# A change to a kernel

A Trainium2 kernel in raw Bass. Each change is traced through the code before it is run; then its result is given, and at the end why.

## The inputs

From the reference program:

~~~python
D_MODEL = 1024
BATCH = 1
SEQ = 128
DEPTH = 4
DEC_BATCH = 1
DEC_SEQ = 256
PAST_LEN = 128
GRID_W = 64
N_MIXERS = 4
Q_BLOCK = 128
RMS_EPS = 1e-6
ROPE_THETA = 10000.0
NEG_INF = -1e30
D_FF = 2816
FFN_RES = 0.5
N_MOD = 9
HEAD_DIM = 64
A_HEADS = 16
A_KV_HEADS = 4
A_WINDOW = 128
B_HEADS = 16
B_KV_HEADS = 4
C_HEADS = 16
C_Q_RANK = 384
C_KV_RANK = 256
C_NOPE = 64
C_ROPE = 32
C_V = 64
C_QK = C_NOPE + C_ROPE
D_HEADS = 16
NA_ROWS = 8
NA_COLS = 16
NA_QCOLS = 16
NA_KCOLS = 2 * NA_COLS
N_A = (DEPTH + 3) // 4
N_B = (DEPTH + 2) // 4
N_C = (DEPTH + 1) // 4
N_D = DEPTH // 4
kernel_name = 'hybrid_diffusion_interleaved_step'
~~~

The reference program's inputs, by name, type and shape:

~~~text
x_prompt: float32 [1, 128, 1024]
x_sample: float32 [1, 256, 1024]
cache_a_k: float32 [1, 1, 128, 4, 64]
cache_a_v: float32 [1, 1, 128, 4, 64]
cache_b_k: float32 [1, 1, 128, 4, 64]
cache_b_v: float32 [1, 1, 128, 4, 64]
cache_c_kv: float32 [1, 1, 128, 256]
cache_c_krope: float32 [1, 1, 128, 32]
cache_d_k: float32 [1, 1, 128, 16, 64]
cache_d_v: float32 [1, 1, 128, 16, 64]
c: float32 [1, 1024]
c_ctx: float32 [1024]
mod_w: float32 [4, 1024, 9216]
mod_b: float32 [4, 9216]
norm_ff1: float32 [4, 1024]
norm_mix: float32 [4, 1024]
norm_ff2: float32 [4, 1024]
ff1_w_gu: float32 [4, 1024, 5632]
ff1_w_down: float32 [4, 2816, 1024]
ff2_w_gu: float32 [4, 1024, 5632]
ff2_w_down: float32 [4, 2816, 1024]
a_w_qkv: float32 [1, 1024, 1536]
a_q_norm: float32 [1, 64]
a_k_norm: float32 [1, 64]
a_sink: float32 [1, 16]
a_w_o: float32 [1, 1024, 1024]
b_w_qkv: float32 [1, 1024, 1536]
b_q_norm: float32 [1, 64]
b_k_norm: float32 [1, 64]
b_w_o: float32 [1, 1024, 1024]
c_w_down: float32 [1, 1024, 672]
c_q_lnorm: float32 [1, 384]
c_kv_lnorm: float32 [1, 256]
c_w_uq: float32 [1, 384, 1536]
c_w_ukv: float32 [1, 256, 2048]
c_q_norm: float32 [1, 96]
c_k_norm: float32 [1, 96]
c_w_o: float32 [1, 1024, 1024]
d_w_qkv: float32 [1, 1024, 3072]
d_q_norm: float32 [1, 64]
d_k_norm: float32 [1, 64]
d_rpb: float32 [1, 16, 15, 31]
d_w_o: float32 [1, 1024, 1024]
~~~

## The kernel

This version passes the check below. Parts that the changes do not touch are left out, as marked.

~~~python
from contextlib import ExitStack
import numpy as np
import concourse.bass as bass
from concourse import mybir
ALU = mybir.AluOpType
ACT = mybir.ActivationFunctionType
AX = mybir.AxisListType
F32 = mybir.dt.float32
F32R = mybir.dt.float32r
P = 128
D = 1024
KD = D // P
N_CTX = 128
N_LAT = 256
N_TOK = N_CTX + N_LAT
TT = N_TOK // P
# ... lines 17 to 23 left out
HD = 64
# ... lines 25 to 29 left out
C_Q_RANK, C_KV_RANK, C_ROPE, C_NOPE = 384, 256, 32, 64
# ... lines 31 to 49 left out
C_BANKS = ((0, 1, 2), (3, 4, 5))
# ... lines 51 to 66 left out
B_S = (0, 2)
B_PT = (4, 5)
B_O = 6
B_P = 7
PAIRS = HEADS // 2
OWN_PAIRS = {"A": 8, "B": 8, "C": 4, "D": 8}
BATCHES = 2 * PAIRS
GROUPS = {"A": 4, "B": 4, "C": 8, "D": 8}
HPG = {"A": 4, "B": 4, "C": 2, "D": 2}
KVPG = {"A": 1, "B": 1, "C": 2, "D": 2}
# ... lines 77 to 80 left out
def chunk_base():
    per = {"F": GU_STEPS + DN_STEPS, "A": 4 + WO_STEPS, "B": 4 + WO_STEPS,
# ... lines 83 to 107 left out
def proj_bank(kind, g, t):
    if kind == "C" and g == 2:
        return (B_P, B_O)[t % 2]
    if t == 1 and (g == 2 or kind == "D" and g == 3):
        return B_O
    return (t, (B_PT[1], B_O, B_PT[0], B_P)[t] if kind == "C" else (B_P, B_O, B_WARM)[t % 3], B_P)[min(g, 2)]
def per_pair(kind):
    return HPG[kind] // 2
SPREAD = (((0, 0, 6, True),), ((0, 6, KD, False), (1, 0, 4, True)),
          ((1, 4, KD, False), (2, 0, 2, True)), ((2, 2, KD, True),))
def fills(kind, b):
    g, i = divmod(b, 2 * per_pair(kind))
    if b >= BATCHES or g + 2 >= GROUPS[kind]:
# ... lines 121 to 125 left out
def chunks_split(kind, b):
    g, i = divmod(b, 2 * per_pair(kind))
    if b >= BATCHES or i != (3 if per_pair(kind) == 2 else 0):
# ... lines 129 to 142 left out
class Count:
    def __init__(self, sem, start=0):
        self.sem, self.n, self.at = sem, start, {}
    def mark(self, key, times=1):
        self.at[key] = self.n
        self.n += times
    def after(self, key, i=0):
        return self.at[key] + i + 1
class Chain:
    def __init__(self, eng, s):
        self.eng, self.sem, self.base, self.per, self.i, self.local = eng, s, 0, 0, None, 0
# ... lines 154 to 156 left out
    def link(self, ins):
        ins.then_inc(self.sem, 1)
        self.local += 1
        self.eng.wait_ge(self.sem, self.value())
# ... lines 161 to 165 left out
def qkt_types(kind, p):
    if kind in "AB":
# ... lines 168 to 171 left out
def build(nc, a, out):
    with ExitStack() as ctx:
        def sb(name, shape, dt=F32):
            return ctx.enter_context(nc.sbuf_tensor(name, shape, dt))[:]
        def sem(name):
            return ctx.enter_context(nc.semaphore(name))
        ps = ctx.enter_context(nc.psum_tensor("ps", [P, 8, 512], F32))[:]
        x = sb("x", [P, KD, N_TOK])
        h_room = [sb(f"h_{what}", [P, KD * N_ROW + ROOM_LO], F32R) for what in ("hi", "lo")]
# ... lines 181 to 187 left out
        ident = sb("ident", [P, P])
        ones = sb("ones", [P, P])
# ... lines 190 to 215 left out
        boot_rows_ready = sem("boot_rows_ready")
        boot_turned = sem("boot_turned")
        mod_in = sem("mod_in")
        slab_used = sem("slab_used")
        act_ready = Count(sem("act_ready"), 2)
        x_updated = Count(sem("x_updated"), 2)
        sq_ready = Count(sem("sq_ready"))
        ssq_ready = Count(sem("ssq_ready"), 1)
        silu_ready = Count(sem("silu_ready"))
        act_hi_ready = Count(sem("act_hi_ready"))
        prod_ready = Count(sem("prod_ready"))
        a_ready = Count(sem("a_ready"))
        u_ready = Count(sem("u_ready"), 2)
        rbc_ready = Count(sem("rbc_ready"))
        shift_hi_ready = Count(sem("shift_hi_ready"))
        stats_made = Count(sem("stats_made"))
        ms_ready = Count(sem("ms_ready"))
        rstd_ready = Count(sem("rstd_ready"))
        rbc_made = Count(sem("rbc_made"))
        xr_ready = Count(sem("xr_ready"))
        h_hi_ready = Count(sem("h_hi_ready"))
        h_ready = Count(sem("h_ready"))
        proj_made = Count(sem("proj_made"))
# ... lines 239 to 244 stand in the diff
        qn_ready = Count(sem("qn_ready"))
        qkt_made = Count(sem("qkt_made"))
        qkt_ready = Count(sem("qkt_ready"))
        s_made = Count(sem("s_made"))
        max_ready = Count(sem("max_ready"))
        sink_shifted = Count(sem("sink_shifted"))
        exp_ready = Count(sem("exp_ready"))
        p_scaled = Count(sem("p_scaled"))
        pt_made = Count(sem("pt_made"))
        pt_ready = Count(sem("pt_ready"))
        o_made = Count(sem("o_made"))
        ot_hi_ready = Count(sem("ot_hi_ready"))
        ot_ready = Count(sem("ot_ready"))
        wo_half = Count(sem("wo_half"))
        c_raw_ready = sem("c_raw_ready")
        c_kv_made = sem("c_kv_made")
        c_q_made = sem("c_q_made")
        c_q_sq_ready = sem("c_q_sq_ready")
        c_q_ms_ready = Count(sem("c_q_ms_ready"))
        c_q_rs_ready = Count(sem("c_q_rs_ready"))
        c_rstd_ready = Count(sem("c_rstd_ready"))
        c_norm_ready = Count(sem("c_norm_ready"))
        c_t_made = sem("c_t_made")
# ... lines 268 to 277 left out
        sq_ready.mark(-1, KD)
        ssq_ready.mark(-1, KD)
        for s in range(N_STAGE):
            kind = stage_kind(s)
            n_chunks = CB[s + 1] - CB[s]
            w_split_hi.mark(s, n_chunks)
            w_split_lo.mark(s, n_chunks)
            w_used.mark(s, n_chunks)
            if kind == "F":
                for c in (act_ready, a_ready, u_ready, silu_ready, act_hi_ready, prod_ready):
                    c.mark(s, GU_STEPS)
                rbc_ready.mark(s)
                shift_hi_ready.mark(s)
            else:
                if kind == "C":
                    for key in ("q ms", "q", "kv ms", "kr", "kv"):
                        c_norm_ready.mark(key)
                    for c in (c_rstd_ready, c_q_ms_ready, c_q_rs_ready):
                        c.mark("q ms")
                    c_rstd_ready.mark("kv ms")
                    for g in range(GROUPS[kind]):
                        kr_scaled.mark((s, g))
                        c_rotated.mark((s, g))
                if kind in "AB":
                    gains_made.mark(s)
                for g in range(GROUPS[kind]):
                    proj_made.mark((s, g), proj_tiles(kind) - 1)
                    raw_ready.mark((s, g), proj_tiles(kind))
# ... lines 306 to 311 stand in the diff
                for p in range(PAIRS):
                    types = len(qkt_types(kind, p))
                    qkt_made.mark((s, p), types)
                    qkt_ready.mark((s, p), types)
                    for i in range(2):
                        for c in (s_made, max_ready, sink_shifted, exp_ready, p_scaled, o_made):
                            if c is not sink_shifted or kind == "A":
                                c.mark((s, p, i))
                        pt_made.mark((s, p, i), 2)
                        pt_ready.mark((s, p, i), 2)
                    ot_hi_ready.mark((s, p))
                    ot_ready.mark((s, p))
                wo_half.mark(s, WO_STEPS)
                for g in range(GROUPS[kind]):
                    n_kv += 32 if kind != "C" or g == 0 else 0
                    kv_sent[s, g] = n_kv
            kv_sent[s] = n_kv
            for c in (x_updated, sq_ready):
                c.mark(s, KD)
            ssq_ready.mark(s, KD if stage_kind(s + 1) == "F" else KD - 1)
            for c in (ms_ready, rstd_ready, rbc_made, stats_made):
                c.mark(s)
            for c in (xr_ready, h_hi_ready, h_ready):
                if kind != "F":
                    c.mark(s, 2 * KD)
                elif c is not xr_ready:
                    c.mark(s, KD)
        tiles = {}
        for kind in "FABCD":
            with ExitStack() as own:
                def part(name, shape, dt=F32):
                    return own.enter_context(nc.sbuf_tensor(f"{kind}_{name}", shape, dt))[:]
                v = tiles[kind] = {}
                if kind == "F":
# ... lines 346 to 348 left out
                    v["act"] = [part(f"act_{what}", [P, KF * N_TOK + 120], F32R) for what in ("hi", "lo")]
# ... lines 350 to 353 left out
                nh = HPG[kind] + KVPG[kind]
# ... lines 355 to 359 left out
                if kind == "C":
                    v["qraw"] = [part(f"qraw{i}", [P, TT, 2, C_QK]) for i in range(2)]
                    v["kraw"] = [part(f"kraw{i}", [P, 4, 2, C_NOPE]) for i in range(2)]
                    v["qn"] = part("qn", [P, 4, 4, C_QK])
# ... lines 364 to 399 left out
                else:
                    v["raw"] = [part(f"raw{i}", [P, TT, QKV_W]) for i in range(4)]
                    v["nrm"] = part("nrm", [P, TT, nh * HD])
                    v["qn"] = part("qn", [P, TT, (HPG[kind] + 2) * HD])
                    v["g"] = part("g", [P, nh * HD])
                    v["qt"] = rbc[:, 0:N_TOK].unsqueeze(1)
                    v["kt"] = part("kt", [P, 1, N_TOK])
                    v["ck"] = part("ck", [P, KV_HEADS if kind in "AB" else HEADS // 2, N_PAST])
                    v["cv"] = part("cv", [P, (KV_HEADS if kind in "AB" else HEADS) * HD])
# ... lines 409 to 411 left out
                    if kind in "AB":
                        v["rope"] = part("rope", [P, 2, nh * HD])
                        v["cos"] = part("cos", [P, 2, HD])
                        v["sin"] = part("sin", [P, 2, HD])
                        v["cg"] = part("cg", [P, 2, nh * HD])
                        v["sg"] = part("sg", [P, 2, nh * HD])
                    if kind == "A":
# ... lines 419 to 442 left out
        mixer_loads = {
            "A": ["g", "cos", "sin", "mask", "sink", "ck", "cv"],
# ... lines 445 to 449 left out
        for kind in "ABCD":
# ... lines 451 to 453 left out
        scale_of = {"A": HD ** -0.5, "B": HD ** -0.5, "C": C_QK ** -0.5, "D": HD ** -0.5}
        n_down = {"A": 0, "B": 0, "C": 2, "D": 0}
# ... lines 456 to 474 left out
        def _(sp):
            def load_w(n, par, dst_w, src):
                sp.wait_ge(w_split_lo.sem, n + par + 1)
                sp.dma_start(w_raw[par][:, 0:dst_w], src).then_inc(w_landed[par], 16)
# ... lines 479 to 489 left out
            sp.dma_start(ident[:], a["ident"]).then_inc(consts_in, 16)
# ... lines 491 to 499 left out
            for s in range(N_STAGE):
# ... lines 501 to 519 left out
                else:
                    for c in range(CB[s + 1] - CB[s]):
                        src, n = chunk_src(s, c)
                        load_w(CB[s] + c - c % 2, c % 2, n, src)
# ... lines 524 to 532 left out
        def _(pool):
            pool.memset(ones[:], 1.0).then_inc(pool_step, 1)
            pool.memset(neghalf[:], -0.5).then_inc(pool_step, 1)
            pool.wait_ge(pool_step, 2)
            def power(dst, src, ready, key, done):
                pool.wait_ge(ready.sem, ready.after(key))
                n = src.shape[1]
                pool.tensor_tensor(dst, src, neghalf[:, 0:n], ALU.pow).then_inc(done.sem, 1)
            for s in range(N_STAGE):
# ... lines 542 to 548 left out
                for name in mixer_loads[kind]:
                    dst = v[name][:, 3, :] if name == "kr" else v[name][:]
                    pool.dma_start(dst, a[f"{kind.lower()}_{name}"]).then_inc(mixer_in, 16)
                def load_bias(g):
                    if g >= 2:
                        pool.wait_ge(max_ready.sem, max_ready.after((s, g - 2, 1)))
                    for rl in range(2):
                        for h in range(2):
                            src = a["d_rpb"]
                            at = ((2 * g + h) * RPB_R + 5 - rl) * RPB_W
                            pool.dma_start(v["bias"][g % 2][GRID_W * rl:GRID_W * (rl + 1), h],
                                           bass.AP(tensor=src.tensor, offset=src.offset + at,
                                                   ap=[[1, GRID_W], [RPB_W, 6], [1, GRID_W]])
                                           ).then_inc(bias_in[g % 2], 16)
                def rotate(g):
                    raw = v["raw"][g % 4][:, 1:TT, 0:(HPG[kind] + KVPG[kind]) * HD]
# ... lines 565 to 567 left out
                    for e in range(2):
                        ins = pool.tensor_tensor(v["rope"].rearrange(pair, two=2)[:, :, :, e],
                                                 raw.rearrange(pair, two=2)[:, :, :, 1 - e],
                                                 v["sg"].rearrange(pair, two=2)[:, :, :, e], ALU.mult)
                    ins.then_inc(rope_ready.sem, 1)
# ... lines 573 to 575 left out
                if kind == "C":
                    for c, key in enumerate(("q ms", "kv ms")):
                        power(v["crs"][:, c, :], v["cms"][:, c, :], c_norm_ready, key, c_rstd_ready)
                    pool.wait_ge(c_norm_ready.sem, c_norm_ready.after("kv"))
                    pool.wait_ge(mixer_in, n_loads[kind])
                    for name, src in (("new_c_kv", v["cdn"][:, 0, C_Q_RANK:C_Q_RANK + C_KV_RANK]),
                                      ("new_c_krope", v["cdn"][:, 0, C_Q_RANK + C_KV_RANK:C_DOWN])):
                        pool.dma_start(out[name], src).then_inc(kv_out, 16)
                for g in range(GROUPS[kind]):
                    nh = {"A": 15, "B": 15, "C": 14, "D": 12}[kind]
                    at = 0
                    if kind == "C" and g == 0:
                        at = 2 * TT
                        power(v["hrs"][0][:, 0:at], v["hms"][:, 0:at], c_q_ms_ready, "q ms", c_q_rs_ready)
                    if kind in "AB":
                        rotate(g)
                    power(v["hrs"][g % len(v["hrs"])][:, at:nh], v["hms"][:, at:nh], hms_ready, (s, g), hrs_ready)
                    if kind == "C":
                        if g == 0:
                            pool.wait_ge(c_krr_ready, 1)
                        else:
                            pool.wait_ge(qkt_made.sem, qkt_made.after((s, g - 1), 3))
                        pool.wait_ge(hrs_ready.sem, hrs_ready.after((s, g)))
                        r = v["hrs"][g % 2][:, 2 * TT:nh].rearrange("p (t h) -> p t h", h=2).unsqueeze(3)
# ... lines 600 to 605 stand in the diff
                        kw = KVPG[kind] * HD
                        pool.wait_ge(qn_ready.sem, qn_ready.after((s, g)))
                        key = v["kout"][:] if kind == "D" else v["qn"][:, 0, HPG[kind] * HD:HPG[kind] * HD + kw]
                        pool.dma_start(out[f"new_{kind.lower()}_k"][:, g * kw:(g + 1) * kw], key).then_inc(kv_out, 16)
                        pool.dma_start(out[f"new_{kind.lower()}_v"][:, g * kw:(g + 1) * kw],
                                       v["raw"][g % 4][:, 0, QKV_W - kw:QKV_W]).then_inc(kv_out, 16)
            pool.wait_ge(kv_out, kv_sent[N_STAGE - 1])
        @block.tensor
        def _(pe):
            chain = Chain(pe, pe_step)
            pe.sem_inc(w_used.sem, 2)
            def stay_busy(n, bank):
# ... lines 618 to 623 stand in the diff
                    mm = pe.matmul(ps[:, B_NORM, t:t + 1], ssq[:, t * P:(t + 1) * P], ones[:, 0:1],
                                   start=True, stop=True)
                mm.then_inc(stats_made.sem, 1)
            def mixer_stats(s):
                pe.wait_ge(ssq_ready.sem, ssq_ready.after(s - 1, KD - 2))
                for t in range(TT):
                    pe.matmul(ps[:, t, 0:1], ssq[:, t * P:(t + 1) * P], ones[:, 0:1], start=True, stop=False)
                pe.matmul(ps[:, B_WARM, 0:2 * P].rearrange("p (b c) -> p b c", b=2), ones[:],
                          ident[:].unsqueeze(1).to_broadcast([P, 2, P]), start=True, stop=True)
                pe.wait_ge(sq_ready.sem, sq_ready.after(s - 1, KD - 1))
                for t in range(TT):
                    mm = pe.matmul(ps[:, t, 0:1], sq[1][:, t * P:(t + 1) * P], ones[:, 0:1], start=False, stop=True)
                mm.then_inc(stats_made.sem, 1)
            def broadcast(s):
                pe.wait_ge(rstd_ready.sem, rstd_ready.after(s))
                for t in range(TT):
                    mm = pe.transpose(ps[:, B_NORM, t * P:(t + 1) * P], rstd[:, t:t + 1].to_broadcast([P, P]), ident[:])
                mm.then_inc(rbc_made.sem, 1)
            def gu_first(s):
                h_hi, h_lo = input_of(s)
                pe.wait_ge(w_split_lo.sem, w_split_lo.after(s, 0))
                w = [q[0][:, 0:GU_CHUNK].rearrange("p (k u c) -> p k u c", k=KD, u=2) for q in (w_hi, w_lo)]
                for k in range(KD):
# ... lines 647 to 723 left out
                pe.wait_ge(w_split_hi.sem, w_split_hi.after(s, c))
                pe.wait_ge(w_split_lo.sem, w_split_lo.after(s, c))
                for k in range(KD):
                    for t in range(proj_tiles(kind)):
                        if t < 2:
                            pe.wait_ge(h_ready.sem, h_ready.after(s, 2 * k + t))
                        project(s, 0, t, (k,))
            def turn_qk(s, p, types):
                kind = stage_kind(s)
                v = tiles[kind]
                g = p // per_pair(kind)
                if kind != "C":
                    pe.wait_ge(qn_ready.sem, qn_ready.after((s, g)))
                elif "q" in types:
                    pe.wait_ge(c_rotated.sem, c_rotated.after((s, g)))
                    if p == 0:
                        pe.wait_ge(raw_ready.sem, raw_ready.after((s, 1), 2))
                else:
                    pe.wait_ge(qn_ready.sem, qn_ready.after((s, g)))
                    pe.wait_ge(kr_scaled.sem, kr_scaled.after((s, g)))
                if p >= 2:
                    pe.wait_ge(pt_ready.sem, pt_ready.after((s, p - 2, 1), 1))
                for i, (what, n, w) in enumerate(qkt_types(kind, p)):
# ... lines 747 to 752 stand in the diff
                        for t in range(4 if what == "k" else TT):
                            src = v["qn"][:, t, 2 + n, :] if what == "k" else v["qraw"][g % 2][:, t, n, :]
                            mm = pe.transpose(ps[0:w, bank, t * P:(t + 1) * P], src, ident[:])
                    else:
                        at = (p % per_pair(kind)) * P if what == "q" else HPG[kind] * HD
                        for t in range(TT):
                            mm = pe.transpose(ps[:, bank, t * P:(t + 1) * P], v["qn"][:, t, at:at + P], ident[:])
                    mm.then_inc(qkt_made.sem, 1)
            def scores(s, b):
                kind = stage_kind(s)
                v = tiles[kind]
                p, x = divmod(b, 2)
                g, at, lat = p // per_pair(kind), first_col(x), 1 + x
                if x == 0:
                    pe.wait_ge(qkt_ready.sem, qkt_ready.after((s, p), len(qkt_types(kind, p)) - 1))
                if b >= 2:
                    pe.wait_ge(exp_ready.sem, exp_ready.at[(s, p, x)] - 1)
                elif b == 1:
                    pe.wait_ge(raw_ready.sem, raw_ready.after((s, 1), proj_tiles(kind) - 1))
                def query(i, t):
                    rows = slice(0, C_QK) if kind == "C" else slice(HD * i, HD * i + HD)
                    return v["qt"][rows, i if kind == "C" else 0, t * P:(t + 1) * P]
                def key(i):
# ... lines 776 to 792 left out
            def turn_p(s, b):
                kind = stage_kind(s)
                p, x = divmod(b, 2)
                pe.wait_ge(p_scaled.sem, p_scaled.after((s, p, x)))
                for i in range(2):
                    if b >= 1:
                        pe.wait_ge(pt_ready.sem, pt_ready.at[(s, p, x)] + i - 1)
                    for n in range(4 - x):
                        mm = pe.transpose(ps[:, B_PT[i], n * P:(n + 1) * P],
                                          tiles[kind]["p"][b % 3][:, i, n * P:(n + 1) * P], ident[:])
                    mm.then_inc(pt_made.sem, 1)
            def values(s, b, tiles_of):
                kind = stage_kind(s)
                v = tiles[kind]
                p, x = divmod(b, 2)
                g, at, lat = p // per_pair(kind), first_col(x), 1 + x
                pe.wait_ge(pt_ready.sem, pt_ready.after((s, p, x), 1))
                if x == 0 and p >= 1:
                    pe.wait_ge(ot_ready.sem, ot_ready.after((s, p - 1)))
                def out(i, t):
                    return ps[HD * i:HD * i + HD, B_O, t * P:(t + 1) * P]
                def val(t, i):
# ... lines 815 to 821 left out
                    return v["raw"][g % 4][:, t, col:col + HD]
                def turned(i, col):
                    return v["pt"][2 * (b % 2) + i][:, col:col + P]
                if b == 0:
                    g_last, t_last = {"A": (2, 1), "B": (2, 1), "C": (2, 3), "D": (3, 1)}[kind]
# ... lines 827 to 884 left out
            def turn_latent(rows, what):
                pe.wait_ge(c_norm_ready.sem, c_norm_ready.after(what))
                for n in rows:
                    for t in range(TT):
                        mm = pe.transpose(ps[:, CT_BANKS[n], t * P:(t + 1) * P],
                                          tiles["C"]["cdn"][:, t, n * P:(n + 1) * P], ident[:])
# ... lines 891 to 910 left out
            def up(s, g, t, what):
                v = tiles["C"]
                par = (n_down["C"] + g) % 2
                lh, at, w, col, n = ((v["cqT_hi"], v["cqT_lo"]), 0, C_UQ_W, 0, KQ) if what == "q" else (
# ... lines 915 to 924 left out
            def boot_rows_of_modulation():
                pe.wait_ge(consts_in, 16)
                pe.wait_ge(cond_t_ready, 2)
                for c in range(2):
                    for k in range(KD):
                        mm = pe.transpose(ps[:, 2 * c + k // 4, (k % 4) * P:(k % 4 + 1) * P],
                                          cond_t[:, k, c:c + 1].to_broadcast([P, P]), ident[:])
# ... lines 932 to 941 left out
                rows = ident.rearrange("p (n c) -> p n c", n=4)[:, :, 0:2]
# ... lines 943 to 949 left out
            for s in range(N_STAGE):
# ... lines 951 to 971 left out
                n_g = GROUPS[kind]
                if kind == "C":
                    compress(s)
                    first_groups(s)
                else:
                    first_projection(s)
                    for t in range(TT - 1):
                        projection(s, 1, t)
                    projection(s, 1, TT - 1, 0, KD - 2)
                if kind == "C":
                    turn_qk(s, 0, "q")
                    turn_qk(s, 0, "k")
                else:
                    turn_qk(s, 0, "qk")
                if kind != "C":
                    projection(s, 1, TT - 1, KD - 2, KD)
                pe.wait_ge(mixer_in, n_loads[kind])
                for b in range(BATCHES + 3):
                    first, last = ahead(kind, b)
                    ahead_of_scores = fills(kind, b)[:1] if kind == "C" and b == 0 else []
                    for piece in ahead_of_scores:
                        projection(s, *piece)
                    if b < BATCHES:
# ... lines 995 to 1000 stand in the diff
                        if not piece[-1] and piece not in ahead_of_scores:
                            projection(s, *piece)
                    turn = b % 2 == 1 and b + 1 < BATCHES
                    if turn and kind == "C":
                        if b >= 3:
                            values(s, b - 3, "l")
                        turn_qk(s, (b + 1) // 2, "q")
                        if b >= 3:
                            values(s, b - 3, "c")
                        turn_qk(s, (b + 1) // 2, "k")
                    else:
                        if b >= 3:
                            values(s, b - 3, "cl")
                        if turn:
                            turn_qk(s, (b + 1) // 2, "qk")
                    for piece in fills(kind, b):
                        if piece[-1]:
                            projection(s, *piece)
                    for m, p in last:
                        output(s, m, p)
                begun = [[q for b in range(BATCHES + 3) for z in ahead(kind, b) for m, q in z if m == i] for i in range(KD)]
                for c in range(WO_STEPS):
                    n = n_down[kind] + n_g + c
# ... lines 1024 to 1035 left out
        def _(act):
            chain = Chain(act, act_step)
# ... lines 1038 to 1041 left out
            def split_hi_half(n, par, w, half):
# ... lines 1043 to 1045 left out
                ins = act.activation(w_hi[par][:, cols], w_raw[par][:, cols], ACT.Copy)
                if half == 1:
                    ins.then_inc(w_split_hi.sem, 1)
# ... lines 1049 to 1087 left out
            def raw(s, g, t):
# ... lines 1089 to 1098 left out
                if kind != "C":
                    act.activation(v["raw"][g % 4][:, t, :], bank[:, 0:QKV_W], ACT.Copy).then_inc(raw_ready.sem, 1)
# ... lines 1101 to 1106 left out
            def squares_of(s, g):
# ... lines 1108 to 1110 left out
                if kind != "C":
                    if g >= 1:
                        done = hms_ready if kind == "D" else qn_ready
                        act.wait_ge(done.sem, done.after((s, g - 1)))
                    nn = (HPG[kind] + KVPG[kind]) * HD
                    act.activation(v["nrm"][:], v["raw"][g % 4][:, :, 0:nn], ACT.Square).then_inc(rsq_ready.sem, 1)
# ... lines 1117 to 1123 left out
            def qk_copies(s, p):
                kind = stage_kind(s)
                v = tiles[kind]
                for i, (what, n, w) in enumerate(qkt_types(kind, p)):
                    act.wait_ge(qkt_made.sem, qkt_made.after((s, p), i))
                    dst = v["kt" if what == "k" else "qt"][0:w, n, :]
                    src = ps[0:w, B_PT[i % 2], 0:dst.shape[1]]
                    if kind in "AB":
                        act.activation(dst, src, ACT.Copy).then_inc(qkt_ready.sem, 1)
                    else:
                        j = 0 if what == "q" else 1
                        act.activation(dst, src, ACT.Copy, scale=v["gT"][0:w, j:j + 1]).then_inc(qkt_ready.sem, 1)
            def context_probabilities(s, b):
                kind = stage_kind(s)
                v = tiles[kind]
                p, x = divmod(b, 2)
# ... lines 1140 to 1146 left out
            def latent_probabilities(s, b):
                kind = stage_kind(s)
                p, x = divmod(b, 2)
# ... lines 1150 to 1152 left out
                for i in range(2):
                    j = n - 2 + i
                    ins = act.activation(pr[:, i, at:at + w], ps[:, B_S[b % 2] + i, at:at + w], ACT.Exp,
                                         bias=st[:, 1, j:j + 1], scale=query_scale(kind, p, i, 1 + x),
                                         accum_out=st[:, 2, j:j + 1])
                if kind == "A":
                    act.wait_ge(sink_shifted.sem, sink_shifted.after((s, p, x)))
                    ins = act.activation(st[:, 3, 0:n], st[:, 3, 0:n], ACT.Exp)
                ins.then_inc(exp_ready.sem, 1)
            def p_copy(s, b):
                kind = stage_kind(s)
                p, x = divmod(b, 2)
# ... lines 1165 to 1167 left out
                for i in range(2):
                    act.wait_ge(pt_made.sem, pt_made.after((s, p, x), i))
                    act.activation(tiles[kind]["pt"][2 * (b % 2) + i][:, 0:w], ps[:, B_PT[i], 0:w],
                                   ACT.Copy).then_inc(pt_ready.sem, 1)
            def o_hi(s, p):
                act.wait_ge(o_made.sem, o_made.after((s, p, 1)))
                act.activation(turned_out(stage_kind(s), p)[0], ps[:, B_O, 0:N_TOK],
                               ACT.Copy).then_inc(ot_hi_ready.sem, 1)
            def compress(s):
                v = tiles["C"]
                def down(c, t):
                    w, at = C_DOWN_COLS[c], C_Q_RANK * c
                    src, n = ps[:, C_BANKS[c][t], :], (C_Q_RANK, C_KV_RANK)[c]
                    act.activation(v["cdn"][:, t, at:at + w], src[:, 0:w], ACT.Copy)
                    chain.link(act.activation(v["junk"][:, 0:n], src[:, 0:n], ACT.Square,
# ... lines 1183 to 1203 left out
                for t in range(TT):
                    act.wait_ge(c_q_made, t + 1)
                    raw_queries(0, t)
                    ins = act.activation(v["sq0"][:, t].rearrange("p h d -> p (h d)"),
                                         ps[:, proj_bank("C", 0, t), 0:C_UQ_W], ACT.Square)
                ins.then_inc(c_q_sq_ready, 1)
# ... lines 1210 to 1233 left out
            for s in range(N_STAGE):
# ... lines 1235 to 1261 left out
                for t in range(last + 1):
                    raw(s, 0, t)
                squares_of(s, 0)
                split_chunk(nd + 2)
                for t in range(last + 1):
                    if t == last and kind != "C":
                        qk_copies(s, 0)
                    raw(s, 1, t)
# ... lines 1270 to 1272 left out
                for b in range(BATCHES + 3):
                    done = [[(g, t) for g, t, k0, k1, at_end in fills(kind, b) if k1 == KD and at_end == late]
                            for late in (False, True)]
                    if 2 <= b < BATCHES + 2 and not (per_pair(kind) == 1 and b == BATCHES - 3):
# ... lines 1277 to 1282 left out
                    if kind in "AB":
                        for g, t in done[0]:
                            raw(s, g, t)
                    raw_first = kind == "C" and b < 2
                    if raw_first:
                        for g, t in done[0]:
                            raw(s, g, t)
                    copies = b % 2 == 1 and b + 1 < BATCHES
                    copies_first = kind in "AB" or not fills(kind, b) or (kind in "CD" and b == 1)
                    if copies and copies_first:
                        qk_copies(s, (b + 1) // 2)
                    if b < BATCHES:
                        context_probabilities(s, b)
                        if kind in "CD" and b % 2 == 0 and not raw_first:
                            for g, t in done[0]:
                                raw(s, g, t)
                        if per_pair(kind) == 1 and b == BATCHES - 4:
                            p_copy(s, b - 1)
                        latent_probabilities(s, b)
                        if kind in "CD" and b % 2 == 1 and not raw_first:
                            for g, t in done[0]:
                                raw(s, g, t)
# ... lines 1305 to 1311 left out
                    for g, t in done[1]:
                        raw(s, g, t)
                    half = b - (BATCHES - 3 if per_pair(kind) == 2 else BATCHES - 2)
# ... lines 1315 to 1317 left out
                    g, i = divmod(b, 2 * per_pair(kind))
# ... lines 1319 to 1326 left out
        def _(dve):
            chain = Chain(dve, dve_step)
# ... lines 1329 to 1335 left out
            def bias_and_scale():
                dve.wait_ge(mod_in, 32)
                b = mod_b.rearrange("p (q t m) -> p q t m", t=3, m=KD)
                chain.link(dve.scalar_tensor_tensor(out=b[:, :, 1, :], in0=b[:, :, 1, :], scalar=1.0, in1=gains[:],
                                                    op0=ALU.add, op1=ALU.mult))
                b3 = mod_b.rearrange("p (l q t m) -> p l q t m", q=3, t=3, m=KD)
                for q in (0, 2):
                    chain.link(dve.tensor_scalar(b3[:, :, q, 2, :], b3[:, :, q, 2, :], FFN_RES, None, ALU.mult))
# ... lines 1344 to 1360 left out
            def boot_modulation():
                dve.wait_ge(boot_turned, 1)
                got = ps[:, B_BOOT[1], 0:32].rearrange("p (q n c) -> p n q c", q=4, n=4)
                for t in range(BOOT_PARTS):
                    def by_row(z):
                        return z.rearrange("p (n q) -> p n q", n=2).unsqueeze(3).to_broadcast([P, 2, 4, 2])
                    z = mod[:, t * KD:(t + 1) * KD, :].rearrange("p (n q) c -> p n q c", n=2)
                    src = got[:, 2 * t:2 * t + 2]
                    if t == 1:
                        chain.link(dve.tensor_tensor(z, src, by_row(gains[:, 0, :]), ALU.mult))
                        src = z
                    ins = dve.tensor_tensor(z, src, by_row(mod_b[:, t * KD:(t + 1) * KD]), ALU.add)
                ins.then_inc(slab_used, 2 * BOOT_PARTS * KD)
            def mod_ready(s, t):
                dve.wait_ge(slab_used, used(KD * (3 * s + t + 1) - 1))
            def inverse_rms(s):
# ... lines 1377 to 1380 left out
                chain.link(dve.memset(ssq[:], 0.0))
            def next_lo(s, m):
# ... lines 1383 to 1389 left out
                for c, (i, j) in enumerate(((0, P), (P, N_TOK))):
                    ins = dve.scalar_tensor_tensor(out=h_lo[:, m, i:j], in0=x[:, m, i:j], scalar=mm[:, KD + m, c:c + 1],
                                                   in1=h_hi[:, m, i:j], op0=ALU.mult, op1=ALU.subtract)
                ins.then_inc(h_ready.sem, 1)
# ... lines 1394 to 1425 left out
            def residual(s, m, bank, done, val):
                dve.wait_ge(done, val)
                g = mod[:, 3 * KD * (s % 3):3 * KD * (s % 3 + 1), :]
                for c, (i, j) in enumerate(((0, P), (P, N_TOK))):
                    xs, gate = x[:, m, i:j], g[:, 2 * KD + m, c:c + 1]
                    ins = dve.scalar_tensor_tensor(out=xs, in0=ps[:, bank, i:j], scalar=gate, in1=xs,
                                                   op0=ALU.mult, op1=ALU.add)
                ins.then_inc(x_updated.sem, 1)
            def gu_step(s, j, par, w_next):
# ... lines 1435 to 1440 left out
                for c, (a0, a1) in enumerate(((0, P), (P, N_TOK))):
                    ins = dve.scalar_tensor_tensor(out=tmp[par][:, a0:a1], in0=tmp[par][:, a0:a1],
                                                   scalar=tmp[par][:, N_TOK + c:N_TOK + c + 1],
                                                   in1=sq[par][:, a0:a1], op0=ALU.add, op1=ALU.mult)
                ins.then_inc(prod_ready.sem, 1)
# ... lines 1446 to 1467 left out
            def mixer_constants(s):
# ... lines 1469 to 1471 left out
                if kind == "C":
                    chain.link(dve.tensor_scalar(v["gT"][:, 0:1], v["gT"][:, 0:1], scale_of["C"], None, ALU.mult))
                    tail = v["g"][:, 0, C_NOPE:C_QK]
                    chain.link(dve.tensor_tensor(v["cg"][:], v["cos"][:], tail.unsqueeze(1).to_broadcast([P, 2, C_ROPE]),
# ... lines 1476 to 1478 left out
                    for e in range(2):
                        other = g2[:, :, 1 - e].unsqueeze(1).to_broadcast([P, 2, C_ROPE // 2])
                        chain.link(dve.tensor_tensor(sg[:, :, :, e], sin[:, :, :, e], other, ALU.mult))
                if kind in "AB":
                    nh = HPG[kind] + KVPG[kind]
                    g4 = v["g"].rearrange("p (h e two) -> p h e two", h=nh, two=2)
                    for t in range(2):
                        cos = v["cos"][:, t, :].unsqueeze(1).to_broadcast([P, nh, HD])
                        chain.link(dve.tensor_tensor(v["cg"][:, t, :].rearrange("p (h d) -> p h d", h=nh),
                                                     v["g"].rearrange("p (h d) -> p h d", h=nh), cos, ALU.mult))
                        for e in range(2):
                            sg = v["sg"][:, t, :].rearrange("p (h e two) -> p h e two", h=nh, two=2)[:, :, :, e]
                            sin = v["sin"][:, t, :].rearrange("p (e two) -> p e two", two=2)[:, :, e]
                            chain.link(dve.tensor_tensor(sg, g4[:, :, :, 1 - e],
                                                         sin.unsqueeze(1).to_broadcast([P, nh, HD // 2]), ALU.mult))
                    dve.sem_inc(gains_made.sem, 1)
                if kind == "A":
                    chain.link(dve.tensor_scalar(v["nsink"][:], v["sink"][:], -1.0, None, ALU.mult))
            def head_sums(s, g):
# ... lines 1498 to 1500 left out
                if kind == "C":
                    for z, n, at in ((v["sqq"], 6, 0), (v["sqk"], 8, 6))[1 if g == 0 else 0:]:
                        chain.link(dve.tensor_reduce(v["hms"][:, at:at + n].rearrange("p (t h) -> p t h", h=2), z,
                                                     AX.X, ALU.add))
                    k = v["hms"][:, 6:14].rearrange("p (t h) -> p t h", h=2)
                    chain.link(dve.tensor_tensor(k, k, v["krsq"][:].unsqueeze(2).to_broadcast([P, 4, 2]), ALU.add))
                    first, n, width = 6 if g == 0 else 0, 14, C_QK
                else:
                    first = 0
                    nh = HPG[kind] + KVPG[kind]
                    n, width = TT * nh, HD
                    chain.link(dve.tensor_reduce(v["hms"][:, 0:n].rearrange("p (t h) -> p t h", h=nh),
                                                 v["nrm"].rearrange("p t (h d) -> p t h d", h=nh), AX.X, ALU.add))
                hms = v["hms"][:, first:n]
                dve.tensor_scalar(hms, hms, 1.0 / width, RMS_EPS, ALU.mult, ALU.add).then_inc(hms_ready.sem, 1)
            def rotate_heads(s, g):
                kind = stage_kind(s)
                v = tiles[kind]
                if kind == "D":
                    return
                if kind == "C":
                    ctx = v["qraw"][g % 2][:, 0, :, C_NOPE:C_QK]
                    lat = v["qraw"][g % 2][:, 1:TT, :, C_NOPE:C_QK]
                    gain = v["g"][:, 0, C_NOPE:C_QK].unsqueeze(1).to_broadcast([P, 2, C_ROPE])
                    chain.link(dve.tensor_tensor(ctx, ctx, gain, ALU.mult))
                    pair = "p t h (e two) -> p t h e two"
                    sg = v["sg"].rearrange("p t (e two) -> p t e two", two=2)
                    for e in range(2):
                        by = sg[:, :, :, e].unsqueeze(2).to_broadcast([P, 2, 2, C_ROPE // 2])
                        chain.link(dve.tensor_tensor(v["rope"].rearrange(pair, two=2)[:, :, :, :, e],
                                                     lat.rearrange(pair, two=2)[:, :, :, :, 1 - e], by, ALU.mult))
                    chain.link(dve.tensor_tensor(lat, lat, v["cg"][:].unsqueeze(2).to_broadcast([P, 2, 2, C_ROPE]),
                                                 ALU.mult))
                    chain.link(dve.tensor_tensor(lat, lat, v["rope"][:], ALU.add))
                    dve.sem_inc(c_rotated.sem, 1)
# ... lines 1536 to 1542 stand in the diff
            def scale_heads(s, g):
                kind = stage_kind(s)
                v = tiles[kind]
                qn = v["qn"]
                dve.wait_ge(hrs_ready.sem, hrs_ready.after((s, g)))
                if g >= 1:
                    p = g * per_pair(kind) - 1
                    dve.wait_ge(qkt_made.sem, qkt_made.after((s, p), len(qkt_types(kind, p)) - 1))
                if kind == "C":
                    r = v["hrs"][g % 2][:, 2 * TT:2 * TT + 8].rearrange("p (t h) -> p t h", h=2).unsqueeze(3)
                    dve.tensor_tensor(qn[:, :, 2:4, 0:C_NOPE], v["kraw"][g % 2][:], r.to_broadcast([P, 4, 2, C_NOPE]),
                                      ALU.mult).then_inc(qn_ready.sem, 1)
                    return
# ... lines 1556 to 1566 stand in the diff
                else:
                    dve.tensor_copy(qn[:, :, nh * HD:(nh + 1) * HD], qn[:, :, (nh - 1) * HD:nh * HD]
                                    ).then_inc(qn_ready.sem, 1)
            def rotary_key():
                v = tiles["C"]
                kr, krr, r = v["kr"], v["krr"], v["rope"].rearrange("p t h d -> p (t h) d")
                chain.link(dve.tensor_tensor(krr[:], kr[:], kr[:], ALU.mult))
                chain.link(dve.tensor_reduce(v["krsq"][:], krr[:], AX.X, ALU.add))
                gain = v["g"][:, 1, C_NOPE:C_QK].unsqueeze(1).to_broadcast([P, 4, C_ROPE])
                chain.link(dve.tensor_tensor(krr[:], kr[:], gain, ALU.mult))
                pair = "p t (e two) -> p t e two"
                for e in range(2):
                    chain.link(dve.tensor_tensor(r[:, 0:2].rearrange(pair, two=2)[:, :, :, e],
                                                 krr[:, 1:TT].rearrange(pair, two=2)[:, :, :, 1 - e],
                                                 v["sin"].rearrange(pair, two=2)[:, :, :, e], ALU.mult))
                chain.link(dve.tensor_tensor(krr[:, 1:TT], krr[:, 1:TT], v["cos"][:], ALU.mult))
                chain.link(dve.tensor_tensor(krr[:, 1:TT], krr[:, 1:TT], r[:, 0:2], ALU.add))
            def head_bias(s, g):
                v = tiles["D"]
                dve.wait_ge(bias_in[g % 2], 64 * (g // 2 + 1))
                b = v["bias"][g % 2].rearrange("p h d c -> p (h d) c")
                chain.link(dve.scalar_tensor_tensor(out=b, in0=b, scalar=1 / scale_of["D"],
                                                    in1=v["mask"][:].unsqueeze(1).to_broadcast([P, 12, GRID_W]),
                                                    op0=ALU.mult, op1=ALU.add))
            def maximum(s, b):
                kind = stage_kind(s)
                v = tiles[kind]
                p, x = divmod(b, 2)
# ... lines 1595 to 1597 left out
                if kind == "A":
                    blk = both[:, :, at + (1 - x) * P:at + (2 - x) * P]
                    chain.link(dve.tensor_tensor(blk, blk, v["mask"][:, x, :].unsqueeze(1).to_broadcast([P, 2, P]),
                                                 ALU.add))
                if kind == "D":
# ... lines 1603 to 1607 left out
                    chain.link(dve.tensor_tensor(blk, blk, rev, ALU.add))
                parts = ([(0, P)] if x == 0 else []) + [(at, N_LAT + N_PAST)]
                for j, (col, w) in enumerate(parts):
                    chain.link(dve.tensor_reduce(st[:, 0, 2 * j:2 * j + 2], both[:, :, col:col + w], AX.X, ALU.max))
# ... lines 1612 to 1619 left out
                if kind != "A":
                    dve.tensor_scalar(nb, mx, -scale_of[kind], None, ALU.mult).then_inc(max_ready.sem, 1)
                    return
                def of_heads(t):
                    return t[:, 2 * p:2 * p + 2].unsqueeze(1).to_broadcast([P, n // 2, 2])
# ... lines 1625 to 1630 left out
            def inverse(s, b):
                kind = stage_kind(s)
                v = tiles[kind]
                p, x = divmod(b, 2)
# ... lines 1635 to 1637 left out
                if kind == "A":
                    chain.link(dve.tensor_tensor(st[:, 2, 0:n], st[:, 2, 0:n], st[:, 3, 0:n], ALU.add))
                r = st[:, 4, 0:n]
                chain.link(dve.reciprocal(r, st[:, 2, 0:n]))
                parts = ([(0, P)] if x == 0 else []) + [(at, N_LAT + N_PAST)]
                for j, (col, w) in enumerate(parts):
                    part = pr[:, :, col:col + w]
                    ins = dve.tensor_tensor(part, part, r[:, 2 * j:2 * j + 2].unsqueeze(2).to_broadcast([P, 2, w]),
                                            ALU.mult)
                ins.then_inc(p_scaled.sem, 1)
            def o_lo(s, p):
                hi, lo = turned_out(stage_kind(s), p)
                dve.wait_ge(ot_hi_ready.sem, ot_hi_ready.after((s, p)))
                dve.tensor_tensor(lo, ps[:, B_O, 0:N_TOK], hi, ALU.subtract).then_inc(ot_ready.sem, 1)
            def compress(s):
# ... lines 1653 to 1657 left out
                def normed(c, i, j, key):
                    dve.wait_ge(c_rstd_ready.sem, c_rstd_ready.after(key))
                    for t in range(TT):
                        ins = dve.scalar_tensor_tensor(out=v["cdn"][:, t, i:j], in0=v["cdn"][:, t, i:j],
                                                       scalar=v["crs"][:, c, t:t + 1], in1=v["gd"][:, i:j],
                                                       op0=ALU.mult, op1=ALU.mult)
                    ins.then_inc(c_norm_ready.sem, 1)
# ... lines 1665 to 1683 left out
                chain.link(dve.tensor_reduce(hms.rearrange("p (t h) -> p t h", h=2), v["sq0"], AX.X, ALU.add))
# ... lines 1685 to 1692 left out
            chain.link(dve.memset(ssq[:], 0.0))
            chain.link(dve.memset(rbc[:, N_TOK:N_MOVE], 1.0))
# ... lines 1695 to 1701 left out
            for s in range(N_STAGE):
# ... lines 1703 to 1737 left out
                for b in range(BATCHES + 3):
                    g, i = divmod(b, 2 * per)
                    norm_next = g + 1 < n_g
                    early = kind in "CD" and b % 2 == 0
                    if early and 1 <= b < BATCHES + 1:
# ... lines 1743 to 1749 left out
                    if b < BATCHES:
# ... lines 1751 to 1756 left out
                    if not early and 1 <= b < BATCHES + 1:
# ... lines 1758 to 1771 left out
                    if b == BATCHES:
# ... lines 1773 to 1784 left out
def kernel(**inputs):
# ... lines 1786 to 1801 left out
    a["ident"] = np.eye(P, dtype=np.float32)
# ... lines 1803 to 1808 left out
    def qkv(w, heads, kv_heads, groups):
        w = w.reshape(KD, P, -1)
        nq, nk = heads * HD, kv_heads * HD
# ... lines 1812 to 1825 left out
    for kind in "ab":
# ... lines 1827 to 1845 left out
    a["c_gT"] = np.ones((P, 2), np.float32)
# ... lines 1847 to 1869 left out
    arrays, ins = {}, {}
    for name, v in a.items():
        v = np.ascontiguousarray(v)
        arrays[f"in_{name}"] = v
        ins[name] = nc.dram_tensor(f"in_{name}", v.shape, F32, kind="ExternalInput").ap()
    outputs = {name: nc.dram_tensor(f"out_{name}", shape, F32, kind="ExternalOutput").ap()
               for name, shape in outs.items()}
    build(nc, ins, outputs)
# ... lines 1878 to 1885 left out
~~~

## The check

Each version is built for the chip and then run in the instruction-level simulator with its race detector on. The run must end, and the outputs must be finite and agree with the reference within bounds. A version can fail by a data race, a semaphore race, a deadlock, NaN or inf, wrong values, a read of memory that it has not written, or a refusal by the build. The simulator fills memory that was never written with NaN and refuses most reads of bytes that still belong to an earlier tile.

## Change 1, to the kernel above

~~~diff
--- before.py
+++ after.py
@@ -239,6 +239,8 @@
         raw_ready = Count(sem("raw_ready"))
         rsq_ready = Count(sem("rsq_ready"))
         rope_ready = Count(sem("rope_ready"))
+        ctx_ready = Count(sem("ctx_ready"))
+        keys_twice = Count(sem("keys_twice"))
         gains_made = Count(sem("gains_made"))
         hms_ready = Count(sem("hms_ready"))
         hrs_ready = Count(sem("hrs_ready"))
@@ -306,6 +308,9 @@
                     rsq_ready.mark((s, g))
                     if kind in "AB":
                         rope_ready.mark((s, g))
+                        if g:
+                            ctx_ready.mark((s, g))
+                            keys_twice.mark((s, g))
                     hms_ready.mark((s, g))
                     hrs_ready.mark((s, g))
                     qn_ready.mark((s, g))
@@ -600,6 +605,13 @@
                         pool.tensor_tensor(v["qn"][:, :, 2:4, C_NOPE:C_QK],
                                            v["krr"][:].unsqueeze(2).to_broadcast([P, 4, 2, C_ROPE]),
                                            r.to_broadcast([P, 4, 2, C_ROPE]), ALU.mult).then_inc(kr_scaled.sem, 1)
+                    if kind in "AB" and g:
+                        heads = HPG[kind] * HD
+                        pool.tensor_tensor(v["nrm"][:, 0, :], v["raw"][g % 4][:, 0, 0:heads + HD], v["g"][:],
+                                           ALU.mult).then_inc(ctx_ready.sem, 1)
+                        pool.wait_ge(qn_ready.sem, qn_ready.after((s, g)))
+                        pool.tensor_copy(v["qn"][:, :, heads + HD:heads + 2 * HD],
+                                         v["qn"][:, :, heads:heads + HD]).then_inc(keys_twice.sem, 1)
                     if kind == "D" and 1 <= g and g + 1 < GROUPS[kind]:
                         load_bias(g + 1)
                     if kind != "C":
@@ -618,6 +630,10 @@
                 for _ in range(n):
                     pe.matmul(ps[:, bank, :].rearrange("p (b c) -> p b c", b=4), ones[:],
                               ident[:].unsqueeze(1).to_broadcast([P, 4, P]), start=True, stop=True)
+            def hold_clock(n, s, b):
+                pe.wait_ge(pt_ready.sem, pt_ready.at[(s, *divmod(b, 2))] - 1)
+                for _ in range(n):
+                    pe.matmul(ps[:, B_PT[0], 0:P], ones[:], ident[:], start=True, stop=True)
             def stats(s):
                 pe.wait_ge(ssq_ready.sem, ssq_ready.after(s - 1, KD - 1))
                 for t in range(TT):
@@ -747,6 +763,8 @@
                     if what not in types:
                         continue
                     bank = B_PT[i % 2]
+                    if kind in "AB" and g and what == "k":
+                        pe.wait_ge(keys_twice.sem, keys_twice.after((s, g)))
                     if i >= 2:
                         pe.wait_ge(qkt_ready.sem, qkt_ready.after((s, p), i - 2))
                     if kind == "C":
@@ -995,6 +1013,8 @@
                         scores(s, b)
                     for m, p in first:
                         output(s, m, p)
+                    if kind == "A" and b == BATCHES - 5:
+                        hold_clock(7, s, b - 2)
                     if 2 <= b < BATCHES + 2:
                         turn_p(s, b - 2)
                     for piece in fills(kind, b):
@@ -1536,7 +1556,8 @@
                     return
                 nn = (HPG[kind] + KVPG[kind]) * HD
                 raw, z = v["raw"][g % 4][:, :, 0:nn], v["nrm"]
-                dve.tensor_tensor(z[:, 0, :], raw[:, 0, :], v["g"][:], ALU.mult)
+                if g == 0:
+                    dve.tensor_tensor(z[:, 0, :], raw[:, 0, :], v["g"][:], ALU.mult)
                 chain.link(dve.tensor_tensor(z[:, 1:TT], raw[:, 1:TT], v["cg"][:], ALU.mult))
                 dve.wait_ge(rope_ready.sem, rope_ready.after((s, g)))
                 chain.link(dve.tensor_tensor(z[:, 1:TT], z[:, 1:TT], v["rope"][:], ALU.add))
@@ -1556,11 +1577,18 @@
                 if g >= 1:
                     dve.wait_ge(kv_out, kv_sent[s, g - 1])
                 nh = HPG[kind] + KVPG[kind]
+                if kind in "AB" and g:
+                    dve.wait_ge(ctx_ready.sem, ctx_ready.after((s, g)))
+                    dve.wait_ge(keys_twice.sem, keys_twice.at[s, g])
                 src = v["raw"][g % 4][:, :, 0:nh * HD] if kind == "D" else v["nrm"][:]
                 r = v["hrs"][0][:, 0:TT * nh].rearrange("p (t h) -> p t h", h=nh).unsqueeze(3)
-                chain.link(dve.tensor_tensor(qn[:, :, 0:nh * HD].rearrange("p t (h d) -> p t h d", h=nh),
-                                             src.rearrange("p t (h d) -> p t h d", h=nh),
-                                             r.to_broadcast([P, TT, nh, HD]), ALU.mult))
+                ins = dve.tensor_tensor(qn[:, :, 0:nh * HD].rearrange("p t (h d) -> p t h d", h=nh),
+                                        src.rearrange("p t (h d) -> p t h d", h=nh),
+                                        r.to_broadcast([P, TT, nh, HD]), ALU.mult)
+                if kind in "AB" and g:
+                    ins.then_inc(qn_ready.sem, 1)
+                    return
+                chain.link(ins)
                 if kind == "D":
                     cols = slice(HPG[kind] * HD, nh * HD)
                     dve.tensor_tensor(v["kout"][:], qn[:, 0, cols], v["g"][:, cols], ALU.mult).then_inc(qn_ready.sem, 1)
~~~

### Trace

1. Hunks in order.
 - Two counters, `ctx_ready` and `keys_twice`, both starting at 0.
 - Marks for both, per (s, g), only for kinds A and B and g ≥ 1.
 - Pool: a product into `nrm[:, 0, :]`, a wait on `qn_ready`, and a copy of the key columns of `qn`.
 - PE: `hold_clock`, 7 matmuls into bank `B_PT[0]` = 4, columns 0 to 127.
 - PE: a wait on `keys_twice` before the "k" transposes, g ≥ 1.
 - PE: the call, kind A, b = 16 − 5 = 11, with batch 9.
 - DVE `rotate_heads`: the context product is kept only for g = 0.
 - DVE `scale_heads`: two waits, and for A/B with g ≥ 1 the scaling itself increments `qn_ready`, with no link and no key copy.

2. Counter values. A and B have 4 groups, so each counter is marked 3 times per stage. In stage A, `keys_twice.at` is 0, 1, 2 for g = 1, 2, 3, and `after` is 1, 2, 3. Stage B has `at` 3, 4, 5. Pool increments each once per g ≥ 1, so the counts match. Every use is guarded by `kind in "AB" and g`, so no key is missing. `qn_ready` still gets one increment per group: from the copy at g = 0, from the scaling afterwards, always on DVE.

3. Shapes of the Pool operands. HPG = 4 and KVPG = 1, so `heads` = 256 and `heads + HD` = 320 = nh·HD. `nrm` is [P, 3, 320], `g` is [P, 320], and the raw slice is columns 0 to 319, the same width that `rotate` uses. The copy goes from `qn` columns 256–319 to 320–383, and `qn` has (4+2)·64 = 384 columns. The removed DVE copy used nh·HD = 320 and (nh−1)·HD = 256: the same columns. All operands are fp32 in SBUF, which the Trainium skill allows GpSimd; no PSUM is touched by Pool.

4. Could Pool write `nrm[:, 0, :]` while the squares of the group are still read? For g = 1: ACT writes the squares and increments `rsq_ready`. DVE's `tensor_reduce` reads them under `chain.link`, and only afterwards comes `.then_inc(hms_ready.sem, 1)`. Pool's `power(..., hms_ready, (s, g), hrs_ready)` waits for that before the product is reached. The reduction is therefore complete. The raw read is ordered by the same route, since the Square read the same raw rows. `v["g"]` was read by DVE's linked `mixer_constants` before any head sum, so its load has landed, though the mixer wait itself is in left-out lines.

5. Could the product collide with DVE's `rotate_heads`? DVE writes `z[:, 1:TT]` only, and Pool writes row 0. With `if g == 0` DVE leaves row 0 alone for g ≥ 1, so there is one writer. Is row 0 complete before the scaling reads all of `nrm`? `dve.wait_ge(ctx_ready.sem, ctx_ready.after((s, g)))` stands before the `tensor_tensor`. Without it the raw squares could have been scaled; with it the read is ordered.

6. Next reuse of `nrm`: ACT's `squares_of(s, g + 1)` waits `done.after((s, g - 1))` in its own index, that is `qn_ready` of group g. That increment is now attached to the instruction that reads `nrm`, so it fires after the read. Pool's row 0 write precedes it through `ctx_ready`. No overlap remains.

7. Key columns. At g = 1 DVE waits `keys_twice` ≥ 0: is anything missing there? Columns 320–383 for g = 0 were written by DVE itself, and no Pool copy is outstanding. At g = 2 it waits ≥ 1, the copy of g = 1, which reads 256–319 before DVE overwrites them. At g = 3 it waits ≥ 2. The Pool copy's RAW is covered by `pool.wait_ge(qn_ready.sem, qn_ready.after((s, g)))`. Its write at 320–383 against the previous group's PE transposes is covered through DVE's wait on `qkt_made` of pair g·2 − 1, which precedes the scaling and so `qn_ready`.

8. PE side. "q" transposes read columns 0–255 after `qn_ready`. "k" reads 256–383; 256–319 come from DVE and 320–383 from Pool, and the new `keys_twice.after((s, g))` wait stands before the transposes. For g = 0, `qn_ready` still comes from DVE's copy behind a linked scaling. Both halves are ordered.

9. The scaling is no longer linked: does a later DVE instruction depend on it? The next group's DVE instructions write `hms` and `nrm` and read raw, none reads `qn`; its scaling writes `qn` again, but behind DVE's wait on `qkt_made`, whose transposes waited `qn_ready` of this group. `hms` is read by Pool's `power`, and DVE already waited `hrs_ready`. The rewrite of `nrm` rows follows squares that waited `qn_ready`. `hrs[0]` is rewritten by Pool's next `power`, which comes after Pool's own wait on `qn_ready` of this group. `Chain` counts only links made, so dropping one shifts no fixed value. The stores of keys also follow the Pool wait, and `dve.wait_ge(kv_out, kv_sent[s, g - 1])` is kept.

10. Is there a cycle? Group g: Pool power → product → `ctx_ready`; DVE waits it, scales, `qn_ready`; Pool copies, `keys_twice`; PE turns k. DVE's wait on older `keys_twice` points to Pool work of g − 1, and its `qkt_made` wait to PE work of pair 2g − 1. Pool waited on `qn_ready(g)` at this point before too, for the store. All edges point backwards.

11. `hold_clock`. The key is (s, 4, 1); 2 marks per batch put `at` at base + 18, so the wait is base + 17: ACT's copy of batch 8, i = 0, out of bank 4. That is the very value `turn_p(s, 9)` uses for i = 0. Could bank 4 hold another user's data? Pair 5's q transposes went there at b = 9; `scores(10)` waits `qkt_ready` of pair 5, so ACT has read it. Pair 6 is turned only later at b = 11, after `turn_p(9)`. `turn_p(9)` itself writes this bank next, on the same engine, so nothing PE leaves there was live. Matmuls land in program order, and the transposes then overwrite columns 0–383.

12. Does the wait in `hold_clock` stall? Batch 8 was turned by PE at b = 10, and its copy by ACT needs nothing from b = 11; `turn_p(9)` already required it. Operands `ones` and `ident` are [P, P] fp32, the output is 128 columns within one bank, the same form as `stay_busy`.

13. Weighing. No unordered access, unmatched count or cycle turned up. The riskiest new access is Pool's write of `nrm[:, 0, :]`, closed by the `hms_ready` wait in `power` before it and by DVE's `ctx_ready` wait after it. Arithmetic is the same product and the same copy. Remaining doubt lies in left-out waits around `rotate` and the DVE loop. The forecast is that the version passes.

Verdict before the run: it passes the check (chance of passing: 90 in 100).

### Result

The version passed the check. It also gave the right result on a Trainium2 chip.

## Why change 1 passed

A near version failed with a data race:

~~~text
PsumBankConflict: PSUM bank conflict (core 0): Activation READ(ps) and the earlier PE WRITE(ps) both use PSUM bank 6, partitions 0-31, and nothing orders them: the earlier instruction is PE instruction #2180 and engine Activation is only synchronized with PE instructions through #2170.
Prior Instruction I-2726 :  PE Matmult out=[dt.float32@ps_set+3456:[[4096, 128], [1, 128]]] in=[dt.float32@ident_set:[[128, 128], [1, 128]], dt.float32@ones_set:[[128, 128], [1, 128]]] start_tensor_calc=True stop_tensor_calc=True tile_size=(128, 128) tile_position=(0, 0) 
[cut]
~~~

From that version to this one:

~~~diff
--- before.py
+++ after.py
@@ -631,7 +631,8 @@
                     pe.matmul(ps[:, bank, :].rearrange("p (b c) -> p b c", b=4), ones[:],
                               ident[:].unsqueeze(1).to_broadcast([P, 4, P]), start=True, stop=True)
-            def hold_clock(n):
+            def hold_clock(n, s, b):
+                pe.wait_ge(pt_ready.sem, pt_ready.at[(s, *divmod(b, 2))] - 1)
                 for _ in range(n):
-                    pe.matmul(ps[:, B_O, N_TOK:N_TOK + P], ones[:], ident[:], start=True, stop=True)
+                    pe.matmul(ps[:, B_PT[0], 0:P], ones[:], ident[:], start=True, stop=True)
             def stats(s):
                 pe.wait_ge(ssq_ready.sem, ssq_ready.after(s - 1, KD - 1))
@@ -1014,5 +1015,5 @@
                         output(s, m, p)
                     if kind == "A" and b == BATCHES - 5:
-                        hold_clock(7)
+                        hold_clock(7, s, b - 2)
                     if 2 <= b < BATCHES + 2:
                         turn_p(s, b - 2)
~~~

The easiest place to break was the filler matmuls of `hold_clock`, which write PSUM and feed nothing. The skill's PSUM page gives the rule: two engines must not touch one bank and quadrant at once, even at disjoint columns. The message applies that rule.

The near version wrote `ps[:, B_O, N_TOK:N_TOK + P]`: 6·512 + 384 = 3456, the offset in the message. Columns 384 to 511 held nothing live, but bank 6 is also read by ACT. The message as printed does not name that read. It is likely `o_hi` of pair 3, which takes `ps[:, B_O, 0:N_TOK]` after waiting only for `o_made`. PE's wait for `ot_ready` of pair 3 comes in `values(s, 8, ...)`, later in b = 11 than the filler.

This version moves the filler to bank 4 and adds `pe.wait_ge(pt_ready.sem, pt_ready.at[(s, *divmod(b, 2))] - 1)`. With batch 9 that is base + 17, ACT's copy of batch 8, i = 0, out of bank 4. `turn_p(s, 9)` needs the same value next. The copies of pair 5 were waited for by `scores(s, 10)`, and pair 6 is turned only after `turn_p`. PE then overwrites the filler in program order.

The trace in hindsight. Step 11 decided it; its recount holds: key (s, 4, 1), `at` = base + 18, wait base + 17. Step 13 called Pool's write of `nrm[:, 0, :]` the "riskiest new access", but the near version broke at `hold_clock`, which step 11 had closed. Step 9's claim that "dropping one shifts no fixed value" rested on left-out `Chain` lines, and step 2's order of stages A and B on an unseen `stage_kind`. Step 11's placing of pair 5's q transposes in bank 4 rested on the left-out order in `qkt_types`, though the wait in `scores` covers every type. The pass settles the left-out waits for the simulator, and the reported chip run gave the right result.

To carry over. When filler matmuls are added to keep TensorE busy, check every other engine's reads and writes of the whole bank and quadrant, not only the columns written, and find the wait that orders each before or after the filler.
